# A change to a kernel

A Trainium2 kernel in raw Bass. Each change is traced through the code before it is run; then its result is given, and at the end why.

## The inputs

From the reference program:

~~~python
D_MODEL = 1024
BATCH = 1
SEQ = 512
DEPTH = 1
DEC_BATCH = 8
DEC_SEQ = 1
PAST_LEN = 512
PAGE_SIZE = 128
H_DIFF = 4
DH_DIFF = 64
H_DSA = 8
DH_DSA = 64
H_IDX = 8
DH_IDX = 64
TOPK_MAX = 256
N_GROUPS = 4
EXPERTS_PER_GROUP = 8
N_EXPERTS = N_GROUPS * EXPERTS_PER_GROUP
D_EXPERT = 512
TOP_K_EXPERTS = 2
ROPE_THETA = 10000.0
EPS = 1e-6
Q_BLOCK = 128
DSA_Q_BLOCK = 64
W_DIFF = H_DIFF * 2 * DH_DIFF
W_DSA = H_DSA * DH_DSA
W_IDX_Q = H_IDX * DH_IDX
SPLIT_SIZES = (W_DIFF, W_DIFF, W_DIFF, W_DSA, W_DSA, W_DSA, W_IDX_Q, DH_IDX, H_IDX, D_MODEL, D_MODEL)
P_TOTAL = 3 * W_DIFF + 3 * W_DSA + W_IDX_Q + DH_IDX + H_IDX + 2 * D_MODEL
kernel_name = 'diffattn_dsa_hiermoe_step'
~~~

The reference program's inputs, by name, type and shape:

~~~text
x_prompt: float32 [1, 512, 1024]
x_sample: float32 [8, 1, 1024]
cache_diff_k: float32 [1, 40, 128, 4, 2, 64]
cache_diff_v: float32 [1, 40, 128, 4, 128]
cache_dsa_k: float32 [1, 40, 128, 8, 64]
cache_dsa_v: float32 [1, 40, 128, 8, 64]
cache_idx_k: float32 [1, 40, 128, 64]
page_table: int32 [8, 4]
g_mix: float32 [1, 1024]
w_in: float32 [1, 1024, 5704]
g_q_diff: float32 [1, 64]
g_k_diff: float32 [1, 64]
lam_q1: float32 [1, 64]
lam_k1: float32 [1, 64]
lam_q2: float32 [1, 64]
lam_k2: float32 [1, 64]
g_subln: float32 [1, 128]
g_q_dsa: float32 [1, 64]
g_k_dsa: float32 [1, 64]
w_o_diff: float32 [1, 512, 1024]
w_o_dsa: float32 [1, 512, 1024]
w_out: float32 [1, 1024, 1024]
g_ffn: float32 [1, 1024]
w_group: float32 [1, 1024, 4]
w_router: float32 [1, 1024, 32]
w_gate: float32 [1, 32, 1024, 512]
w_up: float32 [1, 32, 1024, 512]
w_down: float32 [1, 32, 512, 1024]
~~~

## The kernel

This version passes the check below. Parts that the changes do not touch are left out, as marked.

~~~python
import concourse.bass as bass
from concourse import mybir
from contextlib import ExitStack
import numpy as np
F32, I32 = mybir.dt.float32, mybir.dt.int32
ALU = mybir.AluOpType
ACT = mybir.ActivationFunctionType
AX = mybir.AxisListType
D = 1024
KD = D // 128
SEQ, NS = 512, 8
NT = SEQ // 128
TILES = NT + 1
TOK = SEQ + NS
ROWS = [128] * NT + [NS]
H, DH = 8, 64
W = H * DH
NB = W // 128
PAGE, NPAGE = 128, 4
PAST = PAGE * NPAGE
TOPK = 128
P_TOTAL = 7 * W + DH + H + 2 * D
OFF = dict(qd=0, kd=W, vd=2 * W, qs=3 * W, ks=4 * W, vs=5 * W, qi=6 * W, kw=7 * W,
           gd=7 * W + DH + H, gs=7 * W + DH + H + D)
NG, EG = 4, 8
NE = NG * EG
DE = 512
CAP = 64
# ... lines 29 to 36 left out
C_E, C_ET, C_HM, C_IOTA, C_TOK, C_THR, C_MH, C_PAR = 896, 960, 968, 976, 1040, 1045, 1061, 1069
C_DH, C_DB, C_SB, C_END = 1070, 1074, 1082, 1086
def constants():
# ... lines 40 to 47 left out
    c[:64, C_ET:C_HM] = (p[:64, None] // 8) == np.arange(8)
    c[:, C_HM:C_IOTA] = (p[:, None] % 8) == np.arange(8)
    c[:, C_IOTA:C_TOK] = np.arange(64)
    c[:, C_TOK:C_THR] = p[:, None] + 128 * np.arange(TILES) + 1
# ... lines 52 to 58 left out
def rope_table():
    pos = np.full(128 * TILES, PAST, np.float32)
# ... lines 61 to 64 left out
    return np.ascontiguousarray(t.reshape(TILES, 128, 2, DH).transpose(1, 2, 0, 3).reshape(128, -1))
class Chain:
    def __init__(self, eng, sem):
        self.eng, self.sem, self.n = eng, sem, 0
    def __call__(self, ins):
        self.n += 1
        ins.then_inc(self.sem, 1)
        self.eng.wait_ge(self.sem, self.n)
# ... lines 73 to 76 left out
UNITS = [(k, i) for k in ORDER for i in range(TILES)]
# ... lines 78 to 80 left out
WIDTH = {k: W for k in ORDER} | {"kw": DH + H}
# ... lines 82 to 84 left out
def turned_before(u):
    return sum(is_turned(v) for v in UNITS[:u])
def normed_before(u):
    return sum(k in NORMED for k, _ in UNITS[:u])
def small_product(nc, bank, xT, w, steps):
    for j in range(steps):
        for g in range(NB):
            last = nc.tensor.matmul(bank[32 * g:32 * g + NS, 0:128], xT[:, j, 0:NS], w[:, j, 128 * g:128 * g + 128],
                                    start=j == 0, stop=j == steps - 1)
    return last
def page_of(sp, s, b, n):
    if (b, n) in s.pages:
        return s.pages[b, n]
    return sp.value_load(s.ptab[0:1, NPAGE * b + n:NPAGE * b + n + 1], min_val=0, max_val=s.pool - 1)
# ... lines 99 to 102 left out
def normalise_inputs(nc, io, s):
    with ExitStack() as ctx:
        sq = ctx.enter_context(nc.sbuf_tensor("n_sq", [128, D], F32))
        ms = ctx.enter_context(nc.sbuf_tensor("n_ms", [128, TILES], F32))
        rs = ctx.enter_context(nc.sbuf_tensor("n_rs", [128, TILES], F32))
        xn = ctx.enter_context(nc.sbuf_tensor("n_xn", [128, 2, D], F32))
        tp = ctx.enter_context(nc.psum_tensor("n_tp", [128, 2, 4, 128], F32))
        sem = lambda n: s.first_sems.append(nc.alloc_semaphore("n_" + n)) or s.first_sems[-1]
        x_in = [sem("x_first"), sem("x_rest")]
        consts_in, x_sq, x_scaled, turned, evicted, tables_in, scales = map(
            sem, ["consts_in", "x_sq", "x_scaled", "turned", "evicted", "tables_in", "scales"])
# ... lines 114 to 144 left out
        def _(dve):
            for i, p in enumerate(ROWS):
# ... lines 147 to 151 left out
                if i:
                    dve.wait_ge(tables_in, 80)
                    for e in range(2):
                        nc.vector.tensor_tensor(s.rg[:, i - 1, e], s.rope[:, e], bcast(s.gains[:, i - 1, :], TILES, 1), ALU.mult)
# ... lines 156 to 160 left out
        def _(pe):
            pe.wait_ge(consts_in, 32)
            for i, p in enumerate(ROWS):
                pe.wait_ge(x_scaled, i + 1)
                for h in range(2):
                    if i:
                        pe.wait_ge(evicted, 2 * (i - 1) + h + 1)
                    for j in range(4):
                        last = nc.tensor.transpose(tp[:, h, j, 0:p], xn[0:p, i % 2, (4 * h + j) * 128:(4 * h + j + 1) * 128],
                                                   s.ident[0:p, 0:p])
                    last.then_inc(turned, 1)
IDX_FROM = 12
# ... lines 173 to 178 stand in the diff
        sb = lambda n, sh, dt=F32: ctx.enter_context(nc.sbuf_tensor("p_" + n, sh, dt))
        ps = lambda n, sh: ctx.enter_context(nc.psum_tensor("p_" + n, sh, F32))
        sem = lambda n: s.next_sems.append(nc.alloc_semaphore("p_" + n)) or s.next_sems[-1]
        sq = sb("sq", [128, 2, W])
        ms, rs = sb("ms", [128, 2, H]), sb("rs", [128, 2, H])
        t0, ta, tb = sb("t0", [128, W]), sb("ta", [128, W]), sb("tb", [128, W])
        y = sb("y", [128, 4, W])
        qiT, kiT = sb("qiT", [128, NB, SEQ]), sb("kiT", [128, SEQ])
        kiTs = sb("kiTs", [128, NS])
        wi = sb("wi", [128, TILES, H])
        relu = sb("relu", [128, 2, W])
# ... lines 190 to 198 stand in the diff
        tp = [ps(f"tp{n}", [128, W]) for n in range(2)]
# ... lines 200 to 208 stand in the diff
        lprod = t0[:, 4 * DH:6 * DH].rearrange("p (n d) -> p n d", n=2)
# ... lines 210 to 217 stand in the diff
            if k in STORED and k[0] == "k":
                slot_stores[u % 4] += 1
            y_of[u] = slot_stores[u % 4]
        out_of = dict(kw="ki", ks="ks", kd="kd", vs="vs", vd="vd")
        @block.sync
        def _(sp):
            sp.dma_start(s.ptab[:], io["page_table"].rearrange("b n -> (b n)").unsqueeze(0)).then_inc(ptab_in, 16)
            for n, l in enumerate(("lam_q1", "lam_q2", "lam_k1", "lam_k2")):
                sp.dma_start(lams[:, n, :], io[l].to_broadcast([128, DH])).then_inc(lams_in, 16)
            sp.dma_start(s.gsub[:], io["g_subln"].rearrange("a p -> p a"), allow_slow_non_contiguous=True).then_inc(lams_in, 16)
            sp.wait_ge(ptab_in, 16)
            def index_pages(samples):
                for b in samples:
                    for n in range(NPAGE):
# ... lines 232 to 238 stand in the diff
                if k in STORED:
                    sp.wait_ge(y_ready, u + 1)
                    dst = io["new_%s_%s" % (out_of[k], "p" if i < NT else "s")]
                    dst = dst[128 * i:128 * i + p] if i < NT else dst[:]
                    if k[0] == "v":
                        sp.dma_start(dst, s.v[k][:, i, :] if i < NT else s.row[k][:]).then_inc(s.v_stored, 16)
                    else:
                        n = DH if k == "kw" else W
                        sp.dma_start(dst, y[0:p, u % 4, 0:n]).then_inc(stored[u % 4], 16)
                c = u // TILES
# ... lines 249 to 251 left out
                if u == U - TILES + 1:
# ... lines 253 to 255 left out
                    for n in range(KEY_PLACES):
                        page = page_of(sp, s, 0, n)
                        sp.dma_start(s.key_page[:, n, :], io["cache_diff_k"][0, page].rearrange("p h c d -> p (h c d)")).then_inc(s.key_in[n], 16)
# ... lines 259 to 263 left out
                if u == TILES - 1:
# ... lines 265 to 268 left out
        def _(pe):
            nt = ne = 0
            def turn(u):
# ... lines 272 to 277 left out
                if nt >= 2:
                    pe.wait_ge(turn_out, nt - 1)
                bank = tp[nt % 2]
                if k == "qi" and i == NT:
                    for h in range(H):
                        last = nc.tensor.transpose(bank[0:DH, NS * h:NS * h + NS], y[0:p, u % 4, DH * h:DH * h + DH], s.ident[0:p, 0:p])
                else:
                    for j in range(1 if k == "kw" else NB):
                        last = nc.tensor.transpose(bank[:, p * j:p * j + p], y[0:p, u % 4, 128 * j:128 * j + 128], s.ident[0:p, 0:p])
                last.then_inc(turned, 1)
# ... lines 288 to 300 stand in the diff
                if u < U:
                    k, i = UNITS[u]
                    c, p = u // TILES, ROWS[i]
                    if i == 0:
                        pe.wait_ge(s.w_in[c % 2], 16 * (c // 2 + 1))
                    if u >= 3:
                        pe.wait_ge(z_free, u - 2)
                    if i == NT and k != "kw":
# ... lines 309 to 312 left out
                                                    s.w[:, c % 2, j, 0:WIDTH[k]], start=j == 0, stop=j == KD - 1)
                    last.then_inc(proj, 1)
                turn(u - 2)
                if u == IDX_FROM:
                    pe.wait_ge(turn_out, turned_before(2 * TILES))
                for t, h in extras.get(u, ()):
                    bank, r = take_bank(), 64 * (h % 2)
                    nc.tensor.matmul(bank[:, 0:128 * (t + 1)], qiT[r:r + 64, h // 2, 128 * t:128 * t + 128],
# ... lines 321 to 342 stand in the diff
                    pe.wait_ge(samp, 3)
                    bank = take_bank()
                    nc.tensor.matmul(bank[0:NS, :], ew[:], relu_s[:, 0:PAST], start=True, stop=True).then_inc(x_ready, 1)
                    bank = take_bank()
                    nc.tensor.matmul(bank[0:NS, 0:1], ew[:], relu_s[:, PAST:PAST + 1], start=True, stop=True).then_inc(x_ready, 1)
        @block.scalar
        def _(act):
            ns = nt = nx = nz = 0
            for u in range(U + 2):
# ... lines 352 to 354 left out
                if u < U and UNITS[u][1] == NT and UNITS[u][0] != "kw":
                    act.wait_ge(proj, u + 1)
                    if u >= TILES:
                        act.wait_ge(y_ready, u - TILES + 1)
                    for g in range(NB):
                        nc.scalar.copy(zs[:, 128 * g:128 * g + 128], z[u % 3][32 * g:32 * g + NS, 0:128]).then_inc(zs_ready, 1)
                    nz += NB
                    act.wait_ge(zs_ready, nz)
# ... lines 363 to 368 left out
                    ns += 1
                v = u - 2
                if v >= 0 and is_turned(UNITS[v]):
                    k, i = UNITS[v]
                    p = ROWS[i]
                    act.wait_ge(turned, nt + 1)
                    bank = tp[nt % 2]
                    if k == "kw":
# ... lines 377 to 412 stand in the diff
            nc.gpsimd.memset(qblk[:], 0.0).then_inc(blk0, 1)
            for u, (k, i) in enumerate(UNITS):
                if k in NORMED:
                    p = ROWS[i]
                    pool.wait_ge(ms_ready, n + 1)
                    if n >= 2:
                        pool.wait_ge(z_free, u - 1)
                    nc.gpsimd.tensor_scalar(rs[0:p, n % 2, :], ms[0:p, n % 2, :], 1.0 / DH, EPS, ALU.mult, ALU.add).then_inc(pool_chain, 1)
                    pool.wait_ge(pool_chain, n + 1)
                    nc.gpsimd.tensor_tensor(rs[0:p, n % 2, :], rs[0:p, n % 2, :], s.c[0:p, C_MH:C_MH + H], ALU.pow).then_inc(rs_ready, 1)
                    n += 1
        @block.vector
        def _(dve):
            link = Chain(dve, chain)
            nm = nr = nx = 0
            nturn = 0
            heads = lambda ap: ap.rearrange("p (h d) -> p h d", h=H)
# ... lines 430 to 439 left out
            def finish(u):
# ... lines 441 to 443 left out
                bank = z[u % 3]
                dve.wait_ge(proj, u + 1)
                if i == NT and k != "kw":
                    bank = zs
                    dve.wait_ge(zs_ready, NB * sum(j == NT and q != "kw" for q, j in UNITS[:u + 1]))
                if u >= 4:
                    dve.wait_ge(turned, turned_before(u - 3))
                    if y_of[u - 4]:
                        dve.wait_ge(stored[u % 4], 16 * y_of[u - 4])
                if k[0] == "v":
                    nc.vector.tensor_copy(s.v[k][:, i, :] if i < NT else s.row[k][:], bank[0:p, :]).then_inc(z_free, 1)
                    dve.wait_ge(z_free, u + 1)
                    dve.sem_inc(y_ready, 1)
                    return
                if k == "kw":
                    n, hh = DH, 1
                    src = bank[0:p, 0:DH].unsqueeze(1)
                    cos, sin = s.rope[0:p, 0, i, :], s.rope[0:p, 1, i, :]
                elif k == "qi":
                    n, hh = W, H
                    src = heads(bank[0:p, :])
                    cos, sin = s.rope[0:p, 0, i, :], s.rope[0:p, 1, i, :]
                else:
                    n, hh = W, H
# ... lines 468 to 470 left out
                    nc.vector.tensor_tensor(heads(t0[0:p, :]), heads(bank[0:p, :]), bcast(rs[0:p, nr % 2, :], DH, 2), ALU.mult).then_inc(z_free, 1)
# ... lines 472 to 478 left out
                if k == "kw":
                    nc.vector.tensor_scalar(wi[0:p, i, :], bank[0:p, DH:DH + H], float(np.float32(H ** -0.5)), None, ALU.mult).then_inc(wi_ready, 1)
# ... lines 481 to 493 left out
                dve.sem_inc(y_ready, 1)
# ... lines 495 to 498 left out
            def masks():
# ... lines 500 to 503 left out
                nc.vector.tensor_scalar(score_s[:], score_s[:], TAKEN, MASKED, ALU.not_equal, ALU.mult)
            for u in range(U):
# ... lines 506 to 519 left out
                for t, h in extras.get(u, ()):
                    n = 128 * (t + 1)
                    if nx == 0:
                        dve.wait_ge(wi_ready, TILES)
                    dve.wait_ge(relu_done, nx + 1)
                    acc = score[t - 1]
                    ins = nc.vector.scalar_tensor_tensor(acc[:], relu[:, nx % 2, 0:n], wi[:, t, h:h + 1],
                                                         s.c[:, C_E - n:C_E] if h == 0 else acc[:], ALU.mult, ALU.add)
                    ins.then_inc(relu_used, 1)
                    dve.wait_ge(relu_used, nx + 1)
                    dve.sem_inc(x_free, 1)
                    nx += 1
# ... lines 532 to 550 stand in the diff
                        take8(rounds.pop(0))
            masks()
KQV = dict(d=("qd", "kd", "vd"), s=("qs", "ks", "vs"))
A_UNITS = [(t, kind, h) for t in range(NT) for kind in "ds" for h in range(H)]
JOBS = [(t, kind, h if kind == "s" else h // 2, n) for n, (t, kind, h) in enumerate(A_UNITS) if kind == "s" or h % 2]
JOB_OF = {n: next(q for q, j in enumerate(JOBS) if j[3] >= n) for n in range(len(A_UNITS))}
LAG = 3
STEPS = len(A_UNITS) + LAG + 1
PASSES = [(k, c) for k in range(2) for c in range(2)]
GATES = [(q, i) for q in range(len(PASSES)) for i in range(TILES)]
GATE_PARTS = [(u, j) for u, (q, i) in enumerate(GATES) for j in range(KD if i < NT else 1)]
GATE_FROM, GATE_RATE = 1, 2
def gate_parts(step):
    first = GATE_RATE * (step - GATE_FROM)
    return GATE_PARTS[max(first, 0):max(first + GATE_RATE, 0)] if step < STEPS else GATE_PARTS[GATE_RATE * (STEPS - GATE_FROM):]
GATE_DONE = [next(n for n in range(STEPS + 1) if (u, KD - 1 if i < NT else 0) in gate_parts(n)) for u, (q, i) in enumerate(GATES)]
SQUARES_OF_TILE = [max(n for n, (t, kind, h) in enumerate(A_UNITS) if (t, kind) == (tile, "d")) for tile in range(NT)]
KEYS = [(k, b, n) for k in "ds" for b in range(NS) for n in range(NPAGE)]
KEY_FROM, KEY_PLACES = 3, 4
CACHE = dict(kd="cache_diff_k", ks="cache_dsa_k", vd="cache_diff_v", vs="cache_dsa_v")
def attend_prompt(nc, io, s):
    UN, JN = len(A_UNITS), len(JOBS)
    with ExitStack() as ctx:
        sb = lambda n, sh, dt=F32: ctx.enter_context(nc.sbuf_tensor("a_" + n, sh, dt))
        ps = lambda n, sh: ctx.enter_context(nc.psum_tensor("a_" + n, sh, F32))
        sem = lambda n: ctx.enter_context(nc.semaphore("a_" + n))
# ... lines 577 to 581 left out
        page, prods, qB, logit = s.key_page, s.key_prod, s.qB, s.logit
        S = [ps(f"S{n}", [128, W]) for n in range(2)]
        T = [ps(f"T{n}", [128, W]) for n in range(2)]
        O = [ps(f"O{n}", [128, W]) for n in range(2)]
        G = [ps(f"G{n}", [128, W]) for n in range(2)]
        (chain, scored, max_ready, p_ready, combined, turned, copied, pv_done, o_sq, o_ms, o_rs,
         pool_chain, o_ready, o_turned, o_done, gate_made, gate_out, k_used, k_summed) = map(sem, (
             "chain scored max_ready p_ready combined turned copied pv_done o_sq o_ms o_rs "
             "pool_chain o_ready o_turned o_done gate_made gate_out k_used k_summed").split())
        w_more = [sem(f"w_more{n}") for n in range(2)]
        logit_stored = [sem(f"logit_stored{n}") for n in range(2)]
# ... lines 593 to 604 left out
        def _(sp):
            for m, (k, b, n) in enumerate(KEYS):
                nq = m // NPAGE
# ... lines 608 to 611 left out
                if m >= KEY_PLACES:
                    src = io[CACHE["k" + k]][0, page_of(sp, s, b, n)]
                    src = src.rearrange("p h c d -> p (h c d)") if k == "d" else src.rearrange("p h d -> p (h d)")
                    sp.dma_start(page[:, m % KEY_PLACES, :], src).then_inc(page_in[m % KEY_PLACES], 16)
                for q in range(2):
                    if m == GATE_DONE[TILES * q + NT] + 1:
                        sp.wait_ge(gate_made, TILES * (q + 1))
# ... lines 619 to 621 left out
            sp.wait_ge(s.v_stored, 16 * 2 * TILES)
            sp.wait_ge(gate_made, 3 * TILES)
            sp.dma_start(s.wo[0], io["w_o_diff"][0].rearrange("(j p) c -> p j c", p=128)).then_inc(s.wo_in[0], 16)
        @block.tensor
        def _(pe):
# ... lines 627 to 636 left out
            def turn(q):
# ... lines 638 to 645 left out
                for b in range(t + 1):
                    last = nc.tensor.transpose(bank_of["job", q][:, 128 * b:128 * b + 128], src[:, 128 * b:128 * b + 128], s.ident[:])
# ... lines 648 to 659 left out
            def turn_output(g):
                pe.wait_ge(o_ready, g + 1)
                take_turn()
                for j in range(NB):
                    last = nc.tensor.transpose(bank_of["out", g][:, 128 * j:128 * j + 128], on[:, g % 2, 128 * j:128 * j + 128], s.ident[:])
                last.then_inc(o_turned, 1)
            def gates(step):
                for u, j in gate_parts(step):
# ... lines 668 to 702 left out
        def _(act):
            q = 0
            pieces = 0
            def copy(q):
                t = JOBS[q][0]
                act.wait_ge(turned, q + 1)
                if q >= 2:
                    act.wait_ge(pv_done, q - 1)
                nc.scalar.copy(pT[:, q % 2, 0:128 * (t + 1)], bank_of["job", q][:, 0:128 * (t + 1)]).then_inc(copied, 1)
# ... lines 712 to 716 left out
            def gate(u):
# ... lines 718 to 720 left out
                if i == NT:
                    for g in range(NB):
                        last = nc.scalar.copy(s.gate_s[:, q, 128 * g:128 * g + 128], G[u % 2][32 * g:32 * g + NS, 0:128])
                    last.then_inc(gate_out, 1)
                else:
                    if m >= 2:
                        act.wait_ge(logit_stored[m % 2], 16 * (m // 2))
                    nc.scalar.copy(logit[:, m % 2, :], G[u % 2][:]).then_inc(gate_out, 1)
                    act.wait_ge(gate_out, u + 1)
                    act.dma_start(s.gate_rows[m], logit[:, m % 2, :]).then_inc(logit_stored[m % 2], 16)
            for n in range(STEPS):
                if n < UN:
# ... lines 733 to 740 left out
                    nc.scalar.activation(prob[:, n % 4, 0:w], masked[:, n % 3, 0:w], ACT.Exp, bias=nb[:, n:n + 1], scale=DH ** -0.5,
# ... lines 742 to 744 left out
                while q < jobs_upto(n):
                    copy(q)
# ... lines 747 to 754 left out
        def _(pool):
            def key_product(m):
                nq = m // NPAGE
# ... lines 758 to 761 left out
                nc.gpsimd.tensor_tensor(prods[:, m % 2, :], page[:, m % KEY_PLACES, :], qB[:, nq % 2, :], ALU.mult).then_inc(k_used, 1)
# ... lines 763 to 775 left out
        def _(dve):
# ... lines 777 to 789 left out
            def output(g):
                t, d = g // 2, g % 2 == 0
                if d:
# ... lines 793 to 795 left out
                    scale, w = ors[:], 2 * DH
                else:
                    dve.wait_ge(pv_done, last_job[g] + 1)
                    n = 16 * t + 8
                    link(nc.vector.reciprocal(inv[:, n:n + H], sums[:, n:n + H]))
                    scale, w = inv[:, n:n + H], DH
                if g >= 2:
                    dve.wait_ge(o_turned, g - 1)
                nc.vector.tensor_tensor(on[:, g % 2, :].rearrange("p (h e) -> p h e", e=w), O[g % 2][:].rearrange("p (h e) -> p h e", e=w),
                                        bcast(scale, w, 2), ALU.mult).then_inc(o_ready, 1)
            def output_turned(g):
                t, d = g // 2, g % 2 == 0
                dve.wait_ge(o_turned, g + 1)
                dst = s.oT["ds"[g % 2]][:, :, 128 * t:128 * t + 128]
                src = bank_of["out", g][:].rearrange("p (j q) -> p j q", j=NB)
                if d:
                    nc.vector.tensor_scalar(dst, src, s.gsub[:], None, ALU.mult).then_inc(o_done, 1)
                else:
                    nc.vector.tensor_copy(dst, src).then_inc(o_done, 1)
            def key_sum(m):
                k, b, n = KEYS[m]
                dve.wait_ge(k_used, m + 1)
                nc.vector.tensor_reduce(s.sT[k][:, n, H * b:H * b + H], prods[:, m % 2, :].rearrange("p (h d) -> p h d", h=H),
                                        AX.X, ALU.add).then_inc(k_summed, 1)
            q = 0
            for n in range(STEPS):
                if n < UN:
# ... lines 823 to 828 left out
                    link(nc.vector.tensor_tensor_reduce(out=masked[:, n % 3, 0:w], in0=S[n % 2][:, 0:w], in1=mask, scale=1.0, scalar=-3.4e38,
# ... lines 830 to 849 left out
RING = 3
# ... lines 851 to 859 left out
PAGES = [(c, b, n) for _sl in range(SLOTS_A) for c, bs in (VALUES_AT.get(_sl, ("", [])),) for b in bs for n in range(NPAGE)]
# ... lines 861 to 866 left out
def merge(nc, io, s):
    R = NS * H
    with ExitStack() as ctx:
        sb = lambda n, sh, dt=F32: ctx.enter_context(nc.sbuf_tensor("g_" + n, sh, dt))
        ps = lambda n, sh: ctx.enter_context(nc.psum_tensor("g_" + n, sh, F32))
        sem = lambda n: ctx.enter_context(nc.semaphore("g_" + n))
        w_out, merged, page = s.w_out, s.merged, s.page
# ... lines 874 to 879 left out
        nk, nkh, snew = sb("nk", [NS, 2, H]), sb("nkh", [R, 2, H]), sb("snew", [R, 2])
        scp = sb("scp", [128, 3 * 516])
        sc, pr, selb = (scp[0:R, 516 * n:516 * n + PAST + 1] for n in range(3))
# ... lines 883 to 889 left out
        S = [S0, P]
        wr, gT = sb("wr", [128, KD, NG + NE]), sb("gT", [128, KD])
        ms, rs = sb("ms", [128, TILES]), sb("rs", [128, TILES])
# ... lines 893 to 907 left out
        (made, g_exp, gs_exp, y_read, chain, merged_ready, turned, mt_out, summed, x_done, x_in, sel_up, sel_read, nk_ready, nk_up,
         nk_read, sc_ready, max_ready, p_ready, weights, p_turned, a_ready, v_used, o_ready, ov_ready, ext_ready,
         oq_ready, o_sum, orr_ready, o_rs, oT_ready, ms_ready, zeros_ready) = map(sem, (
             "made g_exp gs_exp y_read chain merged_ready turned mt_out summed x_done x_in sel_up sel_read nk_ready nk_up "
             "nk_read sc_ready max_ready p_ready weights p_turned a_ready v_used o_ready ov_ready ext_ready "
             "oq_ready o_sum orr_ready o_rs oT_ready ms_ready zeros_ready").split())
        (wr_in, wr_ready, x_sq, pool_chain, rms, hn_ready, h_turned, hT_out, logits, differ, decided, weighed, ranked, tab_in, shares_in, tabled,
         table_ready) = map(sem, ("wr_in wr_ready x_sq pool_chain rms hn_ready h_turned hT_out logits differ decided weighed ranked tab_in "
                                  "shares_in tabled table_ready").split())
        w_out_in = [sem(f"w_out_in{n}") for n in range(2)]
        gate_in = [sem(f"gate_in{n}") for n in range(2)]
        page_in = [sem(f"page_in{n}") for n in range(PLACES)]
# ... lines 920 to 923 left out
        def _(sp):
            for m, (c, b, n) in enumerate(PAGES):
# ... lines 926 to 930 left out
                sp.dma_start(page[:, m % PLACES, :], src).then_inc(page_in[m % PLACES], 16)
# ... lines 932 to 939 left out
            sp.wait_ge(turned, 2 * TILES)
            load_expert(sp, io, s, 2, 0)
            sp.wait_ge(summed, 2 * TILES - 1)
            load_expert(sp, io, s, 2, 1)
            sp.wait_ge(summed, 2 * TILES)
            load_expert(sp, io, s, 2, 2)
        @block.gpsimd
        def _(pool):
# ... lines 948 to 950 left out
            pool.wait_ge(v_used, 3 * NPAGE * NS // 4)
            for h in range(2):
                pool.dma_start(w_out[:, h], io["w_out"][0][:, W * h:W * h + W].rearrange("(j p) c -> p j c", p=128)).then_inc(w_out_in[h], 16)
            pool.wait_ge(v_used, NPAGE * NS)
# ... lines 955 to 966 left out
            pool.wait_ge(s.h_stored, 16 * TILES)
# ... lines 968 to 971 left out
        def _(pe):
            def product(m):
# ... lines 974 to 977 left out
                bank = ring[m % RING]
# ... lines 979 to 981 left out
                x = s.oT["ds"[k]]
                if i == NT:
                    last = small_product(nc, bank, x[:, :, SEQ:TOK], w, NB)
# ... lines 985 to 1034 left out
            def extract(n):
# ... lines 1036 to 1038 left out
                dst, e, w = ((S0[:, 0:32], C_DB, NS), (S0[:, 128:144], C_SB, 4), (O[:, 0:16], C_SB, 4))[n]
# ... lines 1040 to 1065 left out
            def rank(i):
                a, p = order(i), ROWS[i]
                pe.wait_ge(decided, a + 1)
                dst = ring[2][0:p, 128 + 32 * (a % 2):160 + 32 * (a % 2)]
# ... lines 1070 to 1091 left out
            nc.tensor.matmul(O[0:R, 0:1], s.c[0:NS, C_E:C_ET], s.sel_s[:, PAST:PAST + 1], start=True, stop=True).then_inc(sel_up, 1)
            m = 0
            for sl in range(SLOTS_A):
# ... lines 1095 to 1123 left out
                if sl - 1 in SOFTMAX_AT:
# ... lines 1125 to 1128 left out
                    nc.tensor.matmul(P[0:NS, 256:256 + R], s.c[0:R, C_ET:C_HM], dg[:], start=True, stop=True).then_inc(p_turned, 1)
# ... lines 1130 to 1168 left out
        def _(act):
# ... lines 1170 to 1177 left out
            def copy(i):
                p = ROWS[i]
                x = mT[order(i) % 2]
                for h in range(2):
                    act.wait_ge(turned, half(i, h))
                    if order(i) >= 2:
                        act.wait_ge(summed, half(i, 1) - 4)
                    nc.scalar.copy(x[:, 4 * h:4 * h + 4, 0:p], B[h][:].rearrange("p (j q) -> p j q", j=4)[:, :, 0:p]).then_inc(mt_out, 1)
            def copy_norm(i, h):
# ... lines 1187 to 1190 left out
                nc.scalar.copy(hT[:, a % 2, 4 * h:4 * h + 4, 0:p], ring[h][:].rearrange("p (j q) -> p j q", j=4)[:, :, 0:p]).then_inc(hT_out, 1)
# ... lines 1192 to 1198 left out
            def scale(i):
# ... lines 1200 to 1203 left out
                nc.scalar.activation(hn[0:p, :].rearrange("t (j q) -> t j q", j=KD), s.x[0:p, i, :].rearrange("t (q j) -> t j q", j=KD), ACT.Copy,
                                     scale=rs[0:p, i:i + 1]).then_inc(hn_ready, 1)
                act.wait_ge(hn_ready, a + 1)
                act.dma_start(s.rows[128 * i:128 * i + p, :], hn[0:p, :]).then_inc(s.h_stored, 16)
            def shares(i):
# ... lines 1209 to 1211 left out
                nc.scalar.activation(gexp[0:p, :], dgr[0:p, :], ACT.Exp, scale=rs[0:p, i:i + 1], accum_out=gs[0:p, :]).then_inc(weighed, 1)
                act.wait_ge(differ, 2 * a + 2)
                nc.scalar.activation(dl[0:p, :], dd[0:p, :], ACT.Exp, scale=rs[0:p, i:i + 1]).then_inc(weighed, 1)
            gate_load(0)
            gate_load(1)
            for sl in range(SLOTS_A):
# ... lines 1218 to 1224 left out
                if sl - 1 in SOFTMAX_AT:
                    i = "ds".index(SOFTMAX_AT[sl - 1])
                    act.wait_ge(max_ready, i + 1)
                    nc.scalar.activation(pr[:], sc[:], ACT.Exp, bias=nb[:, i:i + 1], scale=DH ** -0.5, accum_out=sm[:, i:i + 1]).then_inc(p_ready, 1)
# ... lines 1229 to 1261 left out
        def _(dve):
# ... lines 1263 to 1265 left out
            def merge_tile(m):
# ... lines 1267 to 1273 left out
                dst = merged[:, i, W * c:W * c + W]
                v.tensor_tensor(branch[:] if k else dst, ring[m % RING][:], g, ALU.mult).then_inc(y_read, 1)
                if k:
                    dve.wait_ge(y_read, m + 1)
                    v.tensor_tensor(dst, dst, branch[:], ALU.add).then_inc(merged_ready, 1)
            def add_x(i, h):
                dve.wait_ge(summed, half(i, h))
                dve.wait_ge(x_in, 32)
                if i < NT:
                    xs = s.x[:, i, W * h:W * h + W]
                    v.tensor_tensor(xs, S[h][:], xs, ALU.add).then_inc(x_done, 1)
                else:
                    for g in range(NB):
                        xs = s.x[0:NS, NT, W * h + 128 * g:W * h + 128 * g + 128]
                        ins = v.tensor_tensor(xs, S[h][32 * g:32 * g + NS, 0:128], xs, ALU.add)
                    ins.then_inc(x_done, 1)
# ... lines 1290 to 1300 left out
            def weigh(k):
# ... lines 1302 to 1311 left out
                v.tensor_scalar(dg[:], s.ident[0:R, 0:R], pr[:, PAST:PAST + 1], None, ALU.mult).then_inc(weights, 1)
# ... lines 1313 to 1333 left out
            def samples_out(n, src):
                dve.wait_ge(ext_ready, n + 2)
                v.tensor_copy(s.oT["s"][:, :, SEQ + 4 * n:SEQ + 4 * n + 4], src.rearrange("p (j b) -> p j b", j=NB)).then_inc(oT_ready, 1)
            def branches():
                for q, (k, c) in enumerate(PASSES):
# ... lines 1339 to 1341 left out
                    dst = merged_s[:, W * c:W * c + W]
                    for g in range(NB):
                        cols = slice(128 * g, 128 * g + 128)
                        ins = v.tensor_tensor((branch[0:NS, :] if k else dst)[:, cols], ring[m % RING][32 * g:32 * g + NS, 0:128],
                                              gate_s[:, q, cols], ALU.mult)
                    ins.then_inc(y_read, 1)
# ... lines 1348 to 1350 left out
                dve.sem_inc(ms_ready, 1)
# ... lines 1352 to 1406 left out
            dve.sem_inc(sel_read, 1)
# ... lines 1408 to 1410 left out
            dve.sem_inc(nk_ready, 1)
# ... lines 1412 to 1416 left out
            for sl in range(SLOTS_A):
# ... lines 1418 to 1429 left out
                if sl == OD_AT + 4:
                    dve.wait_ge(o_rs, 1)
                    link(v.tensor_scalar(orr[:], orx[:], s.gsub[:], None, ALU.mult))
                    v.tensor_tensor(s.oT["d"][:, :, SEQ:TOK], jb(od[:]), jb(orr[:]), ALU.mult).then_inc(oT_ready, 1)
# ... lines 1434 to 1441 left out
                if sl == 1:
# ... lines 1443 to 1445 left out
                    dve.sem_inc(nk_read, 1)
# ... lines 1447 to 1474 left out
            dve.wait_ge(tabled, TILES)
# ... lines 1476 to 1480 left out
            dve.wait_ge(tabled, TILES + 1)
            v.tensor_copy(s.share[:, 0:NE], TBw)
def experts(nc, io, s):
    with ExitStack() as ctx:
        sb = lambda n, sh, dt=F32: ctx.enter_context(nc.sbuf_tensor("e_" + n, sh, dt))
        ps = lambda n, sh: ctx.enter_context(nc.psum_tensor("e_" + n, sh, F32))
        sem = lambda n: ctx.enter_context(nc.semaphore("e_" + n))
# ... lines 1488 to 1509 left out
        (x_turned, xT_out, g_done, u_done, gated, chain, a_ready, a_turned, aT_out, d_done, y_out, idx_ready, x_started, y_added, y_passed, counted, extra_chain, extra_in,
         extra_tabled, extra_ready) = map(sem, (
# ... lines 1512 to 1548 left out
        def _(sp):
# ... lines 1550 to 1553 left out
            def step(sp, b):
# ... lines 1555 to 1561 left out
        def _(pe):
# ... lines 1563 to 1596 left out
            def step(pe, b):
                pe.wait_ge(xg_in[0], b * 16 + NE * 8 + 16)
                pe.wait_ge(y_out, b + NE)
                pe.sem_inc(x_started, 1)
# ... lines 1601 to 1614 left out
        def _(act):
            for e in range(NE):
# ... lines 1617 to 1624 left out
                for h in range(2):
                    last = nc.scalar.activation(y[j][:, W * h:W * h + W], Y[j][CAP * h:CAP * h + CAP, :], ACT.Copy,
                                                scale=s.share[CAP * h:CAP * h + CAP, e:e + 1])
                last.then_inc(y_out, 1)
            def step(act, b):
# ... lines 1630 to 1633 left out
                for h in range(2):
                    last = nc.scalar.activation(y[0][:, W * h:W * h + W], Y[0][CAP * h:CAP * h + CAP, :], ACT.Copy,
                                                scale=s.share[CAP * h:CAP * h + CAP, bass.ds(b + NE, 1)])
# ... lines 1637 to 1640 left out
        def _(dve):
# ... lines 1642 to 1651 left out
            def blocks_of_experts():
                dve.wait_ge(s.x_stored, 16 * TILES)
# ... lines 1654 to 1714 left out
            def step(dve, b):
# ... lines 1716 to 1727 left out
        def _(pool):
            pool.wait_ge(s.x_stored, 16 * TILES)
# ... lines 1730 to 1747 left out
            def step(pool, b):
# ... lines 1749 to 1752 left out
                pool.sem_inc(idx_ready, 1)
                gather_rows(nc, s, 0, idx[:, 0:1])
                pool.wait_ge(y_out, b + NE + 1)
                pool.sem_inc(y_passed, 1)
# ... lines 1757 to 1762 left out
def step_kernel(nc, io):
# ... lines 1764 to 1772 left out
    with ExitStack() as top:
        sb = tensors(top, "k_")
        sem = lambda n: top.enter_context(nc.semaphore(n))
        s.x = sb("x", [128, TILES, D])
        s.c = sb("c", [128, C_END])
        s.ident = s.c[:, C_ID:C_LT]
        s.xT = sb("xT", [128, KD, TOK])
        s.w = sb("w", [128, 2, KD, W])
        s.oTs = sb("oT", [128, 2, NB, TOK])
        s.oT = {k: s.oTs[:, n] for n, k in enumerate("ds")}
# ... lines 1783 to 1790 left out
        s.w_in = [sem(f"w_in{n}") for n in range(2)]
        s.key_in = [sem(f"key_in{n}") for n in range(KEY_PLACES)]
        s.v_stored = sem("v_stored")
        s.qB_in = [sem(f"qB_in{n}") for n in range(2)]
        s.wo_in = [sem(f"wo_in{n}") for n in range(2)]
# ... lines 1796 to 1815 left out
        sb = tensors(top, "x_")
        s.page = sb("page", [128, PLACES, W])
# ... lines 1818 to 1834 left out
        s.ew_in = [[sem(f"ew_in{n}{j}") for j in range(DEPTH)] for n in range(3)]
        s.xg_in = [sem(f"xg_in{n}") for n in range(2)]
        s.x_stored, s.h_stored = sem("x_stored"), sem("h_stored")
# ... lines 1838 to 1846 left out
def kernel(**inputs):
# ... lines 1848 to 1853 left out
    io = {n[3:]: nc.dram_tensor(n, a.shape, mybir.dt.from_np(a.dtype), kind="ExternalInput").ap() for n, a in arrays.items()}
    for name, shape, _ in OUTPUTS:
        io[name] = nc.dram_tensor("out_" + name, shape, F32, kind="ExternalOutput").ap()
# ... lines 1857 to 1859 left out
~~~

## The check

Each version is built for the chip and then run in the instruction-level simulator with its race detector on. The run must end, and the outputs must be finite and agree with the reference within bounds. A version can fail by a data race, a semaphore race, a deadlock, NaN or inf, wrong values, a read of memory that it has not written, or a refusal by the build. The simulator fills memory that was never written with NaN and refuses most reads of bytes that still belong to an earlier tile.

## Change 1, to the kernel above

~~~diff
--- before.py
+++ after.py
@@ -173,6 +173,7 @@
 IDX_STEPS = [(t, h) for t in range(1, NT) for h in range(H)]
 TK_ROUNDS = TOPK // 8
 KEPT_PAGES = 3
+PAIRS = NS // 2
 def project(nc, io, s):
     U = len(UNITS)
     with ExitStack() as ctx:
@@ -190,9 +191,9 @@
         m8 = sb("m8", [128, 8])
         score, score_s = [t for t in s.sel[1:]], s.sel_s
         zs = sb("zs", [NS, W])
-        pages_i = s.oT["d"][:].rearrange("p j t -> p (j t)")[:, 0:NS * NPAGE * DH].rearrange("p (b n d) -> p b n d", b=NS, n=NPAGE)
-        kTi = s.oT["s"][0:DH].rearrange("p j t -> p (j t)")[:, 0:2 * PAST].rearrange("p (a k) -> p a k", a=2)
-        qblk = sb("qblk", [DH, 72 * NS])
+        pages_i = s.oT["d"][:].rearrange("p j t -> p (j t)")[:, 0:NS * NPAGE * DH].rearrange("p (n b d) -> p n b d", b=NS, n=NPAGE)
+        kTi = s.oT["s"].rearrange("p j t -> p (j t)")[:, 0:2 * PAST].rearrange("p (a k) -> p a k", a=2)
+        qblk, newk = sb("qblk", [128, 80 * PAIRS]), sb("newk", [128, PAIRS])
         relu_s = sb("relu_s", [64, PAST + 1])
         wcol, wtmp, ew = sb("wcol", [64, 1]), sb("wtmp", [64, H]), sb("ew", [64, NS])
         z = [ps(f"z{n}", [128, W]) for n in range(3)]
@@ -200,9 +201,9 @@
         xs = [ps(f"xs{n}", [128, W]) for n in range(2)]
         ss = ps("ss", [64, PAST])
         (proj, z_free, squared, ms_ready, rs_ready, y_ready, turned, turn_out, pool_chain, chain, x_ready, x_free, relu_done, relu_used,
-         wi_ready, ptab_in, pages_in, kTi_ready, ss_ready, samp, blk0, zs_ready) = map(sem, (
+         wi_ready, ptab_in, pages_in, kTi_ready, ss_ready, samp, blk0, zs_ready, newk_ready) = map(sem, (
              "proj z_free squared ms_ready rs_ready y_ready turned turn_out pool_chain chain x_ready x_free relu_done "
-             "relu_used wi_ready ptab_in pages_in kTi_ready ss_ready samp blk0 zs_ready").split())
+             "relu_used wi_ready ptab_in pages_in kTi_ready ss_ready samp blk0 zs_ready newk_ready").split())
         stored = [sem(f"stored{n}") for n in range(4)]
         lams_in, lam_sum, lam_exp, q_stored = map(sem, "lams_in lam_sum lam_exp q_stored".split())
         lams = t0[:, 0:4 * DH].rearrange("p (n d) -> p n d", n=4)
@@ -210,8 +211,9 @@
         lsum, lexp = t0[:, 6 * DH:6 * DH + 2], t0[:, 6 * DH + 2:6 * DH + 4]
         nc.clear_and_free_semaphores(s.first_sems)
         block = ctx.enter_context(nc.Block())
-        extras = {IDX_FROM + n // 2: IDX_STEPS[n:n + 2] for n in range(0, len(IDX_STEPS), 2)}
-        SAMPLE_AT = IDX_FROM + len(IDX_STEPS) // 2
+        SAMPLE_AT = IDX_FROM
+        X_SAMPLE = PAIRS + 3
+        extras = {IDX_FROM + 2 + n // 2: IDX_STEPS[n:n + 2] for n in range(0, len(IDX_STEPS), 2)}
         y_of = {}
         slot_stores = [0, 0, 0, 0]
         for u, (k, i) in enumerate(UNITS):
@@ -232,7 +234,7 @@
                         page = page_of(sp, s, b, n)
                         if n < KEPT_PAGES:
                             s.pages[b, n] = page
-                        sp.dma_start(pages_i[:, b, n, :], io["cache_idx_k"][0, page]).then_inc(pages_in, 16)
+                        sp.dma_start(pages_i[:, n, b, :], io["cache_idx_k"][0, page]).then_inc(pages_in, 16)
             index_pages(range(NS // 2))
             for u, (k, i) in enumerate(UNITS):
                 p = ROWS[i]
@@ -288,13 +290,10 @@
                 nt += 1
             def take_bank():
                 nonlocal ne
-                n_p = len(IDX_STEPS)
-                if 2 <= ne < n_p + 2:
-                    pe.wait_ge(x_free, ne - 1)
-                elif n_p + 2 <= ne < n_p + NS + 2:
-                    pe.wait_ge(kTi_ready, ne - 1 - n_p)
-                elif ne >= n_p + NS + 2:
-                    pe.wait_ge(x_free, ne - 1 - NS)
+                if 2 <= ne < PAIRS + 2:
+                    pe.wait_ge(kTi_ready, ne - 1)
+                elif ne >= PAIRS + 2:
+                    pe.wait_ge(x_free, ne - 1 - PAIRS)
                 ne += 1
                 return xs[(ne - 1) % 2]
             for u in range(U + 2):
@@ -321,22 +320,24 @@
                                      kiT[r:r + 64, 0:128 * (t + 1)], start=True, stop=True).then_inc(x_ready, 1)
                 if u == SAMPLE_AT:
                     pe.wait_ge(pages_in, 16 * NS * NPAGE)
-                    pe.wait_ge(blk0, 2)
-                    for step in range(NS + 1):
-                        if step < NS:
+                    pe.wait_ge(blk0, 3)
+                    for step in range(PAIRS + 1):
+                        if step < PAIRS:
                             bank = take_bank()
                             for n in range(NPAGE):
-                                last = nc.tensor.transpose(bank[0:DH, 128 * n:128 * n + 128], pages_i[:, step, n, :], s.ident[:])
+                                last = nc.tensor.transpose(bank[:, 128 * n:128 * n + 128],
+                                                           pages_i[:, n, 2 * step:2 * step + 2, :].rearrange("p b d -> p (b d)"), s.ident[:])
                             last.then_inc(x_ready, 1)
                         if step == 0:
                             continue
                         b = step - 1
                         pe.wait_ge(kTi_ready, b + 1)
-                        last = nc.tensor.matmul(ss[:], qblk[:, 64 * b:64 * b + 64], kTi[:, b % 2, :], start=b == 0, stop=b == NS - 1)
+                        last = nc.tensor.matmul(ss[:], qblk[:, 64 * b:64 * b + 64], kTi[:, b % 2, :], start=b == 0, stop=b == PAIRS - 1)
                         last.then_inc(ss_ready, 1)
                     bank = take_bank()
-                    for b in range(NS):
-                        nc.tensor.matmul(bank[0:64, 0:1], qblk[:, 64 * b:64 * b + 64], kiTs[0:DH, b:b + 1], start=b == 0, stop=b == NS - 1)
+                    pe.wait_ge(newk_ready, 2)
+                    for b in range(PAIRS):
+                        nc.tensor.matmul(bank[0:64, 0:1], qblk[:, 64 * b:64 * b + 64], newk[:, b:b + 1], start=b == 0, stop=b == PAIRS - 1)
                     pe.wait_ge(wi_ready, TILES)
                     nc.tensor.matmul(bank[0:64, 8:16], s.c[0:NS, C_E:C_ET], wi[0:NS, NT, :], start=True, stop=True).then_inc(x_ready, 1)
                 if u == SAMPLE_AT + 1:
@@ -377,36 +378,38 @@
                         ins = nc.scalar.copy(kiT[:, 128 * i:128 * i + 128] if i < NT else kiTs[:], bank[:, 0:p])
                     elif k == "qi" and i == NT:
                         act.wait_ge(blk0, 1)
-                        ins = nc.scalar.copy(qblk[:].rearrange("d (b c) -> d b c", c=72)[:, :, 0:H],
-                                             bank[0:DH, 0:NS * H].rearrange("d (h b) -> d b h", h=H))
-                        ins.then_inc(blk0, 1)
+                        for r in range(2):
+                            dst = qblk[64 * r:64 * r + 64].rearrange("d (b c) -> d b c", c=80)[:, :, 8 * r:8 * r + H]
+                            nc.scalar.copy(dst, bank[0:DH, 0:NS * H].rearrange("d (h b r) -> d r b h", h=H, r=2)[:, r]).then_inc(blk0, 1)
                     else:
                         dst = (qiT if k == "qi" else s.T[k])[:, :, 128 * i:128 * i + p]
                         ins = nc.scalar.copy(dst, bank[:, 0:NB * p].rearrange("f (j t) -> f j t", j=NB))
                     if not (k == "qi" and i == NT):
                         ins.then_inc(turn_out, 1)
                     else:
-                        act.wait_ge(blk0, 2)
+                        act.wait_ge(blk0, 3)
                         act.sem_inc(turn_out, 1)
                     nt += 1
                 for t, h in extras.get(u, ()):
-                    act.wait_ge(x_ready, nx + 1)
+                    act.wait_ge(x_ready, X_SAMPLE + nx + 1)
                     if nx >= 2:
                         act.wait_ge(relu_used, nx - 1)
                     n = 128 * (t + 1)
-                    nc.scalar.activation(relu[:, nx % 2, 0:n], xs[nx % 2][:, 0:n], ACT.Relu, scale=DH ** -0.5).then_inc(relu_done, 1)
+                    nc.scalar.activation(relu[:, nx % 2, 0:n], xs[(X_SAMPLE + nx) % 2][:, 0:n], ACT.Relu, scale=DH ** -0.5).then_inc(relu_done, 1)
                     nx += 1
                 if u == SAMPLE_AT:
-                    for b in range(NS):
-                        act.wait_ge(x_ready, nx + 1)
+                    for r in range(2):
+                        nc.scalar.copy(newk[64 * r:64 * r + 64, :], kiTs[64 * r:64 * r + 64, :].rearrange("d (b r) -> d r b", r=2)[:, r]
+                                       ).then_inc(newk_ready, 1)
+                    for b in range(PAIRS):
+                        act.wait_ge(x_ready, b + 1)
                         if b >= 2:
                             act.wait_ge(ss_ready, b - 1)
-                        nc.scalar.copy(kTi[:, b % 2, :], xs[nx % 2][0:DH, :]).then_inc(kTi_ready, 1)
-                        nx += 1
-                    act.wait_ge(ss_ready, NS)
+                        nc.scalar.copy(kTi[:, b % 2, :], xs[b % 2][:]).then_inc(kTi_ready, 1)
+                    act.wait_ge(ss_ready, PAIRS)
                     nc.scalar.activation(relu_s[:, 0:PAST], ss[:], ACT.Relu, scale=DH ** -0.5).then_inc(samp, 1)
-                    act.wait_ge(x_ready, nx + 1)
-                    nc.scalar.activation(relu_s[:, PAST:PAST + 1], xs[nx % 2][0:64, 0:1], ACT.Relu, scale=DH ** -0.5).then_inc(samp, 1)
+                    act.wait_ge(x_ready, PAIRS + 1)
+                    nc.scalar.activation(relu_s[:, PAST:PAST + 1], xs[PAIRS % 2][0:64, 0:1], ACT.Relu, scale=DH ** -0.5).then_inc(samp, 1)
         @block.gpsimd
         def _(pool):
             n = 0
@@ -532,19 +535,20 @@
                     if h == H - 1:
                         rounds += [score[t - 1][:]] * TK_ROUNDS
                 if u == SAMPLE_AT:
-                    nx += NS
-                    dve.wait_ge(x_ready, nx + 1)
+                    dve.wait_ge(x_ready, PAIRS + 1)
                     dve.wait_ge(samp, 2)
-                    link(nc.vector.tensor_tensor(wtmp[:], xs[nx % 2][0:64, 8:16], s.c[0:64, C_HM:C_IOTA], ALU.mult))
+                    link(nc.vector.tensor_tensor(wtmp[:], xs[PAIRS % 2][0:64, 8:16], s.c[0:64, C_HM:C_IOTA], ALU.mult))
                     link(nc.vector.tensor_reduce(wcol[:], wtmp[:], AX.X, ALU.add))
                     link(nc.vector.tensor_scalar(ew[:], s.c[0:64, C_ET:C_HM], wcol[:], None, ALU.mult))
                     dve.sem_inc(samp, 1)
                     dve.sem_inc(x_free, 1)
                 if u == SAMPLE_AT + 1:
-                    dve.wait_ge(x_ready, nx + 2)
-                    link(nc.vector.tensor_copy(score_s[:, 0:PAST], xs[(nx + 1) % 2][0:NS, :]))
-                    dve.wait_ge(x_ready, nx + 3)
-                    link(nc.vector.tensor_copy(score_s[:, PAST:PAST + 1], xs[nx % 2][0:NS, 0:1]))
+                    dve.wait_ge(x_ready, PAIRS + 2)
+                    link(nc.vector.tensor_copy(score_s[:, 0:PAST], xs[(PAIRS + 1) % 2][0:NS, :]))
+                    dve.sem_inc(x_free, 1)
+                    dve.wait_ge(x_ready, PAIRS + 3)
+                    link(nc.vector.tensor_copy(score_s[:, PAST:PAST + 1], xs[PAIRS % 2][0:NS, 0:1]))
+                    dve.sem_inc(x_free, 1)
                     rounds += [score_s[:]] * TK_ROUNDS
                 for _ in range(0 if i == NT else 2 if k in NORMED else 5):
                     if rounds:
~~~

### Trace

1. Hunks in order.
- `PAIRS = 4` is new.
- `pages_i` is laid out (n b d), `kTi` takes 128 partitions, `qblk` becomes [128, 320], and `newk` [128, 4] is new.
- The semaphore `newk_ready` is new.
- `SAMPLE_AT` becomes 12 (it was 24), `X_SAMPLE` = 7, and `extras` start at u = 14.
- SP writes `pages_i[:, n, b, :]`.
- PE `take_bank` is renumbered. The sample block runs on pairs, with `blk0` at 3 and `newk`.
- ACT makes two `qblk` copies and two `newk` copies, and its bank parity and `x_ready` offsets change.
- DVE has new `x_ready` offsets and two extra `x_free` increments, and its sample rounds are queued first.

2. Shapes. `pages_i` takes 8·4·64 = 2048 of the 2080 columns in `s.oT["d"]`. `pages_i[:, n, 2*step:2*step+2, :]` is 128 adjacent columns, so the transpose gives [128, 128]: row 64r+d holds sample 2·step+r. Four page transposes fill 512 fp32, one bank. `kTi` takes 1024 of 2080 columns. SBUF use shrinks: `qblk` falls from 2304 to 1280 bytes per partition and `newk` adds 16. The shapes fit.

3. Is the block-diagonal placement right? The copy writes column 80b+8r+h on partitions 64r to 64r+63. The matmul takes `qblk[:, 64*b:64*b+64]`, so the relative column is 16b+8r+h = 8(2b+r)+h, the old row order. For b=3, r=1, h=7 the column is 255, inside 192..255. The source `"d (h b r) -> d r b h"` reads bank column 8h+2b+r, which is where the transpose put sample 2b+r. Other cells come from the gpsimd memset over the whole tile. Output partitions start at 0 and 64 and ACT may read PSUM. The values agree.

4. `blk0`: the memset gives 1. ACT waits for 1, its two copies give 2 and 3, and ACT waits for 3 before `act.sem_inc(turn_out, 1)`. PE waits for 3. Both reads of the `tp` bank therefore finish before `turn_out` frees it.

5. Banks in `take_bank`.
- ne 0..3 are the transposes. ne=2 waits `kTi_ready` 1 and ne=3 waits 2.
- ne=4 (bank 0) waits 3, which is the copy of ne=2.
- ne=5 (bank 1) waits 4, the copy of ne=3.
- ne=6 waits `x_free` 1, raised after DVE's `wtmp` read. DVE had waited for `samp` 2, so ACT's read of that bank is done too.
- ne=7, the first extra, is on bank 1 and waits `x_free` 2, raised after the first `score_s` copy.
- ne=8 waits 3, after the second copy; ne=9 waits 4, after extra 0.
- The last extra, ne=30, waits 25: three sample increments plus 22 extras, so extra 21 (ne=28) is free.
Each use is ordered after the use two earlier.

6. `x_ready`: transposes raise 1..4, the new-key step 5, the two score products 6 and 7, extras 8 onwards. ACT waits b+1, then 5, then `X_SAMPLE + nx + 1` = 8. DVE waits 5, 6, 7. Parities: `xs[PAIRS % 2]` is bank 0 for ne=4, `xs[(PAIRS + 1) % 2]` is bank 1 for ne=5, bank 0 for ne=6, and the extras' `xs[(7 + nx) % 2]` starts at bank 1. All match step 5.

7. `kTi` reuse: for b=2 ACT waits `ss_ready` 1, for b=3 it waits 2. PE multiplies pair b after `kTi_ready` b+1. The `ss` group has start at b=0 and stop at b=3 in its own tile, with the transposes elsewhere. The Trainium skill on PSUM says a first matmul clears bits only in its own bank, so the interleaved transposes leave `ss` alone. The later start at `bank[0:64, 8:16]` leaves data in place, and the column-0 group has ended by then.

8. `newk`: who writes `kiTs[64:128]`? The kw copy takes `bank[:, 0:p]` over all 128 rows, and extras use `kiT[64:128]` for odd heads, so the doubled key is already wanted there. The lines that double it are left out, but the transpose takes y columns 0..127 for the sample tile too. PE waits `newk_ready` 2.

9. Does ACT read `kiTs` after its own write has landed? That copy increments `turn_out`, and ACT does not wait for `turn_out` before the `newk` copies. An indirect path exists: ACT waits `turned` nt+1, and PE's turn nt waited `turn_out` nt-1. By u=12 ACT has handled unit 10. Where unit 10 is turn index 10, PE had seen `turn_out` 9, covering copies 0..8. If kw is the first kind, its sample copy has index 4 and is ordered. If kw is second, the index is 9 and nothing orders it. `ORDER` is left out. The printed branches treat kw first and qi next, which suggests kw leads but does not prove it; the guard `if u >= TILES` proves neither. The point stays open as a possible race.

10. Does moving to u=12 block anything? PE at 12 has already done `turn(10)` and the wait on `turned_before(10)`. The old extras at 12 made PE, ACT and DVE meet at the same place. `wi_ready` 5 and the sample query come from units 0..9. All pages (512) are needed: SP issues half before its loop, and the block at u = 4 is left out. None of SP's printed waits before that point depends on the sample step.

11. Do the top-k rounds still finish? There are 64 rounds. The printed loop at the end of each unit gives a normed kind 2·4 = 8 and a v kind 20, so it gives the six kinds after kw and qi 72. From the old start at u=15 that loop left 64 if the third kind is normed. The new start at u=13 adds 2 slots of that loop, giving 66. Arrivals of 16 are at 13, 17, 21 and 25. With normed kinds at 10..19, that loop uses 10 rounds by 18 out of 32. A v kind at 20..23 uses 20, so by that loop alone 34 rounds are left against 36 slots after 24. No starvation appears.

12. Forecast: banks, counts, placement and rounds close. The riskiest access is ACT's read of `kiTs` for `newk`. It closes through `act.wait_ge(turned, nt + 1)` together with PE's `pe.wait_ge(turn_out, nt - 1)` when kw is the first kind; otherwise a data race would come first. A pass is the likelier result.

Verdict before the run: it passes the check (chance of passing: 66 in 100).

### Result

The version failed with a data race.

~~~text
RaceCondition: Single-core race (core 0)
READ(p_kiTs) without proper synchronization with prior op WRITE(p_kiTs) which is Activation instruction #23, but this READ is only synchronized with Activation instructions through #21.
Prior Instruction I-1598 : ACT TensorCopy wait:S[p_turned]>=10 out=[dt.float32@p_kiTs_set:[[8, 128], [1, 8]]] in=[dt.float32@p_tp1_set:[[512, 128], [1, 8]]]  update:S[p_turn_out]++1
Current Instruction I-1604 : ACT TensorCopy out=[dt.float32@p_newk_set:[[4, 64], [1, 4]]] in=[dt.float32@p_kiTs_set:[[8, 64], [2, 4]]]  update:S[p_newk_ready]++1
~~~

## Trying a fix

Step 9 left this race open. Instruction #23, whose `p_turned` wait is 10, is the `kiTs` copy at turn index 9. The `p_newk` copy reads it, synchronized only through #21. ACT has to wait on `turn_out` for every turned copy issued so far before the `newk` copies.

~~~diff
--- before.py
+++ after.py
@@ -399,4 +399,5 @@
                     nx += 1
                 if u == SAMPLE_AT:
+                    act.wait_ge(turn_out, nt)
                     for r in range(2):
                         nc.scalar.copy(newk[64 * r:64 * r + 64, :], kiTs[64 * r:64 * r + 64, :].rearrange("d (b r) -> d r b", r=2)[:, r]
~~~

ACT's `nt` counts exactly its increments of `turn_out`, one per turned unit, so the wait covers the `kiTs` write and leaves no earlier increment uncounted. The awaited work is already issued on ACT, and its inputs came from turns PE has issued, so no deadlock arises. No memory is added. The remaining risk is a fault hidden behind this one, in the moved sample step or the round schedule, which rests partly on left-out lines. Chance of passing: 87 in 100.

The patched version passed the check.

The run confirms that a wait on `turn_out` before the `newk` copies closes the reported race, and no further fault showed. It settles nothing about the chip. The patch cures the fault. "for every turned copy issued so far" is more than the fault needs: the first ten reach the `kiTs` copy. At u = 12 `nt` is 11 instead of 10 if unit 10 is turned, which rests on the left-out `ORDER`.

## Why change 1 failed

Program order on one engine does not order a read after a write: the message applies this rule, and the Trainium skill on the Vector engine measures the same hazard, including a ScalarE accumulator output. Before the change PE read `kiTs`, behind its own `pe.wait_ge(turn_out, turned_before(2 * TILES))`. The skill's finding that one intervening DVE op removes the hazard is of the Vector engine, so harm from these ACT copies on a chip is unclear.

The trace in hindsight. Step 9 reached the exact place and then step 12 set it aside. Step 9 stated that with kw second "the index is 9 and nothing orders it". Step 12 closed it "when kw is the first kind", an order inferred from the sequence of branches in `finish`. A branch sequence says nothing about `ORDER`.

The printed code did show that no direct wait stood before the `newk` copies, while PE had an explicit `turned_before(2 * TILES)` wait for the same data, covering either order. That asymmetry left the hazard open without settling the order. Step 9 also passed over a hint when it said that the guard `if u >= TILES` "proves neither": the guarded block skips kw, so with kw first its first use is at u = 9 and the guard would always hold, while with another kind first it is false at u = 4. The guard is no proof, but it pointed to kw not leading, and so to the race as the likelier result.

Step 8 noted "PE waits `newk_ready` 2", which orders the consumer of `newk` and not ACT's own read of `kiTs`. The bank, semaphore and placement counts in steps 3 to 7 agree with the code, and the patched version keeps those lines and passes.

To carry over. When a change moves a read onto the engine that wrote the buffer, look for a wait or an explicit drain on that engine that covers that write; a wait kept on another engine, or a chain that trails by a copy, does not order it.
